# Decoder step with differential attention, memory attention and product-key expert layer

A Trainium2 kernel in Tile, and a series of changes to it. Each change is traced through the code, then its result is given.

Weights flow through `load_next` and `split_to`: a DMA fills a `raw` tile, and Scalar and Vector split it into `hi` and `lo` parts that TensorE multiplies in separate passes into PSUM. `tick` is called between matmuls and advances the generators in `stages` one step each, and the first generator in `slow` by a paced cost, so attention, top-k choice and normalization run beside the weight stream. After attention and the residual norm, the expert layer forms activations for 128 key rows in `bigA` and `bigB`, gates them through one-hot matmuls, and accumulates the value rows into eight banks per half, which `evac` adds into `yT`. The last 64 tokens take a gathered path through indirect DMAs. Tile supplies the semaphores and slots, and `tc.manual_schedule()` is in force for the whole kernel.

## The inputs

The reference program's inputs, by name, type and shape:

~~~text
x_prompt: float32 [1, 256, 2048]
x_sample: float32 [1, 32, 2048]
cache_self_k: float32 [1, 1, 256, 1536]
cache_self_v: float32 [1, 1, 256, 1536]
cache_mem_k: float32 [1, 1, 256, 4, 128]
cache_mem_v: float32 [1, 1, 256, 4, 128]
mem_prompt: float32 [1, 256, 2048]
w_in: float32 [1, 2048, 5120]
w_o: float32 [1, 2048, 2048]
w_mem_k: float32 [1, 2048, 512]
w_mem_v: float32 [1, 2048, 512]
rel_bias_table: float32 [32, 6]
diff_lambda: float32 [1, 4, 128]
diff_subln_g: float32 [1, 256]
ln_g: float32 [1, 2, 2048]
ln_b: float32 [1, 2, 2048]
peer_w_q: float32 [1, 2048, 2048]
peer_sub_keys: float32 [1, 8, 2, 128, 128]
peer_u: float32 [1, 16384, 2048]
peer_v: float32 [1, 16384, 2048]
~~~

## The kernel

This version passes the check below. Parts that the changes do not touch are left out, as marked.

~~~python
from collections import deque
from contextlib import ExitStack
import concourse.bass as bass
import concourse.tile as tile
from concourse import mybir
from concourse._compat import with_exitstack
from concourse.masks import make_identity
F32 = mybir.dt.float32
F32R = mybir.dt.float32r
I32 = mybir.dt.int32
U32 = mybir.dt.uint32
AF = mybir.ActivationFunctionType
OP = mybir.AluOpType
AX = mybir.AxisListType
P = 128
D = 2048
DT = 16
NTOK = 288
ND = 224
NPROMPT = 256
NNEW = 32
SW = 1536
HEADS = 6
MEMH = 4
ALPHA = 2.0 ** 0.25
EPS = 1e-5
SCALE = 128.0 ** -0.5
LAM_INIT = 0.8 - 0.6
NEG = -1.0e30
NREL = 416
K = 16
NKEY = 128
SPLIT = 96
AHEAD = 2
RAW = 3
G0 = 64
GFIRST = 40
VEND = 226
URATE = 0.38
@with_exitstack
def tile_stream_step(ctx: ExitStack, tc, xT_d, xn_d, memT_d, ckT_d, cv_d, cmkT_d, cmv_d,
                     win_d, wo_d, wmk_d, wmv_d, rel_d, hot_d, lam_d, sub_d, lncol_d, lnrow_d,
                     wq_d, keys_d, ut_d, u_d, v_d,
                     y_o, kT_o, v_o, mkT_o, mv_o, dbg=None, stop=None):
    nc = tc.nc
    dbg = dbg or {}
    def dump(name, src):
        if name in dbg:
            nc.gpsimd.dma_start(dbg[name], src)
    const = ctx.enter_context(tc.tile_pool(name="const", bufs=1))
    strm = ctx.enter_context(tc.tile_pool(name="strm", bufs=3))
    psA = ctx.enter_context(tc.tile_pool(name="psA", bufs=4, space=bass.MemoryType.PSUM))
    psB = ctx.enter_context(tc.tile_pool(name="psB", bufs=4, space=bass.MemoryType.PSUM))
    dram = ctx.enter_context(tc.tile_pool(name="dram", bufs=1, space=bass.MemoryType.DRAM))
    ctx.enter_context(tc.manual_schedule())
    bank = [0]
    def num():
        bank[0] += 1
        return bank[0]
    def pa():
        return psA.tile([P, 512], F32, tag="a", name=f"pa{num()}")
    def pb():
        return psB.tile([P, 512], F32, tag="b", name=f"pb{num()}")
    def split_to(hi, lo, raw):
        nc.scalar.copy(hi, raw)
        nc.vector.tensor_sub(lo, raw, hi.bitcast(F32))
    keep = ctx.enter_context(tc.tile_pool(name="keep", bufs=1))
    x1g = keep.tile([P, D], F32, tag="x1g", name="x1g")
    e1T = keep.tile([P, ND], F32, tag="e1T", name="e1T")
    e2T = keep.tile([P, ND], F32, tag="e2T", name="e2T")
    gT = keep.tile([P, ND], F32, tag="gT", name="gT")
    ne1T = keep.tile([P, ND], F32, tag="ne1T", name="ne1T")
    ngT = keep.tile([P, ND], F32, tag="ngT", name="ngT")
    gidx = keep.tile([P, 2, 64], I32, tag="gidx", name="gidx")
    ggate = keep.tile([P, 64], F32, tag="ggate", name="ggate")
    gact = keep.tile([P, 2, 64], F32, tag="gact", name="gact")
    x1T_s = dram.tile([DT, P, ND], F32, tag="x1Ts", name="x1Ts")
    oTs = ExitStack()
    oTp = oTs.enter_context(tc.tile_pool(name="oTp", bufs=1, side="right"))
    oTh = oTp.tile([P, DT, NTOK], F32R, tag="oTh", name="oTh")
    oTl = oTp.tile([P, DT, NTOK], F32R, tag="oTl", name="oTl")
    xs = ExitStack()
    xp = xs.enter_context(tc.tile_pool(name="xp", bufs=1))
    xh = xp.tile([P, DT, NTOK], F32R, tag="xh", name="xh")
    xl = xp.tile([P, DT, NTOK], F32R, tag="xl", name="xl")
    mkT = xp.tile([P, MEMH, NPROMPT], F32, tag="mkT", name="mkT")
    mv = xp.tile([P, 2, 512], F32, tag="mv", name="mv")
    ms = ExitStack()
    memp = ms.enter_context(tc.tile_pool(name="memp", bufs=1, side="right"))
    memh = memp.tile([P, DT, NPROMPT], F32R, tag="memh", name="memh")
    meml = memp.tile([P, DT, NPROMPT], F32R, tag="meml", name="meml")
    def flat(t, a, b):
        return t[:, a:b].rearrange("p a b -> p (a b)")
    def mem_chunk(c):
        a, b = 4 * c, 4 * c + 4
        return flat(memT_d, a, b), 1024, flat(memh, a, b), flat(meml, a, b)
    def x_chunk(c):
        a, b = 3 * c, min(3 * c + 3, DT)
        return flat(xT_d, a, b), (b - a) * NTOK, flat(xh, a, b), flat(xl, a, b)
    def weight(src):
        return src, 1024, None, None
    M = [mem_chunk(c) for c in range(4)]
    X = [x_chunk(c) for c in range(6)]
    MK = [weight(wmk_d[h, half]) for h in range(MEMH) for half in range(2)]
    MV = [weight(wmv_d[u]) for u in range(8)]
# ... lines 106 to 117 left out
    Q_TILES = [2 * (pr + 4 * r) + c for pr in range(4) for r in range(2) for c in range(2)]
    plan += [weight(wq_d[t, half]) for half in range(2) for t in Q_TILES[:2]]
    plan += [weight(wq_d[t, half]) for t in Q_TILES[2:] for half in range(2)]
    plan += [weight(ut_d[i, half]) for i in range(NKEY) for half in range(2)]
    plan += [weight(v_d[i * P:(i + 1) * P, half * 1024:(half + 1) * 1024]) for half in range(2) for i in range(NKEY)]
    loaded, parts = {}, {}
    at = {"load": 0, "split": 0, "take": 0}
    def stream(n, ahead=AHEAD):
        while at["split"] <= min(n + ahead, len(plan) - 1):
            k = at["split"]
            while at["load"] <= min(k, len(plan) - 1):
                load_next()
            src, cols, hi, lo = plan[k]
            if hi is None:
                hi = strm.tile([P, 1024], F32R, tag="hi", name=f"hi{k}")
                lo = strm.tile([P, 1024], F32R, tag="lo", name=f"lo{k}")
                parts[k] = (hi, lo)
            split_to(hi, lo, loaded.pop(k)[:, :cols])
            at["split"] += 1
        while at["load"] <= min(n + RAW, len(plan) - 1):
            load_next()
    def load_next():
        k = at["load"]
        src, cols, _, _ = plan[k]
        raw = strm.tile([P, 1024], F32, tag="raw", name=f"raw{k}")
        nc.sync.dma_start(raw[:, :cols], src)
        loaded[k] = raw
        at["load"] += 1
    def take(ahead=AHEAD):
        while plan[at["take"]][2] is not None:
            at["take"] += 1
        n = at["take"]
        at["take"] += 1
        stream(n, ahead)
        return parts.pop(n)
    stages = []
    slow = deque()
    pace = {"rate": 0.0, "left": 0.0}
    def tick():
        for g in list(stages):
            try:
                next(g)
            except StopIteration:
                stages.remove(g)
        pace["left"] = min(pace["left"] + pace["rate"], 2.0 * pace["rate"])
        while pace["left"] > 0 and slow:
            try:
                pace["left"] -= next(slow[0])
            except StopIteration:
                slow.popleft()
    def drain(gen):
        for _ in gen:
            pass
    def mm_unit(ps, half, mh, ml, n, ticks=(3, 7)):
        hi, lo = take()
        for k in range(8):
            d = half * 8 + k
            wh, wl = hi[:, k * P:(k + 1) * P], lo[:, k * P:(k + 1) * P]
            nc.tensor.matmul(ps[:, :n], wh, mh[:, d, :n], start=(d == 0), stop=False)
            nc.tensor.matmul(ps[:, :n], wh, ml[:, d, :n], start=False, stop=False)
            nc.tensor.matmul(ps[:, :n], wl, mh[:, d, :n], start=False, stop=(d == DT - 1))
            if k in ticks:
                tick()
    def proj(mh, ml, n):
        ps = pa()
        for half in range(2):
            mm_unit(ps, half, mh, ml, n)
        return ps
    def rsqrt(pool, out, v, n, rows=P):
        t = pool.tile([P, 3, n], F32, tag=f"rs{n}", name=f"rs{num()}")[:rows]
        nc.vector.tensor_scalar(t[:, 0], v, EPS, None, op0=OP.add)
        nc.scalar.activation(t[:, 1], t[:, 0], AF.Sqrt)
        nc.vector.reciprocal(t[:, 1], t[:, 1])
        nc.vector.tensor_mul(t[:, 2], t[:, 1], t[:, 1])
        nc.vector.tensor_mul(t[:, 2], t[:, 2], t[:, 0])
        nc.vector.tensor_scalar(t[:, 2], t[:, 2], -0.5, 1.5, op0=OP.mult, op1=OP.add)
        nc.vector.tensor_mul(out, t[:, 1], t[:, 2])
    stream(-1)
    ident = const.tile([P, P], F32, tag="ident", name="ident")
    make_identity(nc, ident)
    identr = const.tile([P, P], F32R, tag="identr", name="identr")
    nc.vector.tensor_copy(identr, ident)
    iota = const.tile([P, NKEY], F32, tag="iota", name="iota")
    nc.gpsimd.iota(iota, pattern=[[1, NKEY]], base=0, channel_multiplier=0,
                   allow_small_or_imprecise_dtypes=True)
    lncol = const.tile([P, 2, DT], F32, tag="lncol", name="lncol")
    nc.gpsimd.dma_start(lncol, lncol_d)
    hot = memp.tile([32, NREL], F32, tag="hot", name="hot")
    nc.gpsimd.dma_start(hot, hot_d)
    rel = memp.tile([32, HEADS], F32, tag="rel", name="rel")
    nc.gpsimd.dma_start(rel, rel_d)
    relb = memp.tile([32, HEADS, P], F32, tag="relb", name="relb")
    bvec = memp.tile([P, HEADS, NREL], F32, tag="bvec", name="bvec")
    W = HEADS * NREL
    bias_s = dram.tile([P, W], F32, tag="bias", name="bias_s")
    def bias_job():
        nc.vector.tensor_copy(relb, rel.unsqueeze(2).to_broadcast([32, HEADS, P]))
        yield
        for h in range(HEADS):
            ps = pb()
            nc.tensor.matmul(ps[:, :NREL], relb[:, h], hot, start=True, stop=True)
            yield
            nc.scalar.copy(bvec[:, h], ps[:, :NREL])
        nc.gpsimd.dma_start(bias_s, bvec.rearrange("p a b -> p (a b)"))
# ... lines 222 to 246 left out
    att = ats.enter_context(tc.tile_pool(name="att", bufs=1, side="right"))
    wk = ats.enter_context(tc.tile_pool(name="wk", bufs=2, side="right"))
    b0 = att.tile([P, HEADS, P], F32, tag="b0", name="b0")
    b1 = att.tile([P, HEADS, 2 * P], F32, tag="b1", name="b1")
    bS = att.tile([NNEW, HEADS, NTOK], F32, tag="bS", name="bS")
    bs = bias_s[:]
    def diag(off, rows, n):
        return bass.AP(tensor=bs.tensor, offset=bs.offset + off, ap=[[W - 1, rows], [NREL, HEADS], [1, n]])
    nc.gpsimd.dma_start(b0, diag(288, P, P))
    nc.gpsimd.dma_start(b1, diag(160, P, 2 * P))
    nc.gpsimd.dma_start(bS, diag(32, NNEW, NTOK))
    lamv = att.tile([P, 4, P], F32, tag="lamv", name="lamv")
    nc.gpsimd.dma_start(lamv, lam_d.unsqueeze(0).to_broadcast([P, 4, P]))
    subg = att.tile([P, 2 * P], F32, tag="subg", name="subg")
    nc.gpsimd.dma_start(subg, sub_d.to_broadcast([P, 2 * P]))
    cmk = att.tile([P, MEMH, 256], F32, tag="cmk", name="cmk")
    nc.gpsimd.dma_start(cmk, cmkT_d)
    cmv = att.tile([P, 2, 512], F32, tag="cmv", name="cmv")
    nc.gpsimd.dma_start(cmv, cmv_d)
    lams = att.tile([P, 4], F32, tag="lams", name="lams")
    lamt = att.tile([P, P], F32, tag="lamt", name="lamt")
    neglam = lams[:, 3:4]
    def setup_job():
        nc.vector.memset(b0[0:64, :, 64:128], NEG)
        nc.vector.memset(b1[0:64, :, 192:256], NEG)
        yield
        for j in range(2):
            nc.vector.scalar_tensor_tensor(lamt, lamv[:, 2 * j], 1.0, lamv[:, 2 * j + 1], op0=OP.mult, op1=OP.mult,
                                           accum_out=lams[:, j:j + 1])
        yield
        nc.scalar.activation(lams[:, 0:2], lams[:, 0:2], AF.Exp)
        yield
        nc.vector.tensor_sub(lams[:, 2:3], lams[:, 1:2], lams[:, 0:1])
        nc.vector.tensor_scalar(neglam, lams[:, 2:3], -LAM_INIT, None, op0=OP.add)
    def out_T(ps, kt):
        split_to(oTh[:, kt], oTl[:, kt], ps[:, :NTOK])
    def diff_attend(h, qT, kT, vT, ck, cv):
        vn = wk.tile([P, 2, 256], F32, tag="vn", name=f"vn{h}", bufs=1)
        vs = wk.tile([NNEW, 256], F32, tag="vs", name=f"vs{h}", bufs=1)
        tv, ts = pb(), pb()
        for t in range(2):
            for c in range(2):
# ... lines 289 to 296 left out
        TT = ((0, P, P, b0), (P, P, 2 * P, b1), (NPROMPT, NNEW, NTOK, bS))
        L = [wk.tile([P, 2, nk], F32, tag=f"L{t}", name=f"L{h}_{t}", bufs=1)[:rows]
             for t, (_, rows, nk, _) in enumerate(TT)]
        st = [wk.tile([P, 12], F32, tag=f"st{t}", name=f"st{h}_{t}")[:rows] for t, (_, rows, _, _) in enumerate(TT)]
# ... lines 301 to 325 left out
        def expo(t):
            for c in range(2):
                nc.scalar.activation(L[t][:, c], L[t][:, c], AF.Exp, bias=st[t][:, 2 + c:3 + c],
                                     accum_out=st[t][:, 4 + c:5 + c])
        w = [wk.tile([P, nk], F32, tag=f"w{t}", name=f"w{h}_{t}", bufs=1)[:rows]
             for t, (_, rows, nk, _) in enumerate(TT)]
        def weights(t):
            rows = TT[t][1]
            nc.vector.reciprocal(st[t][:, 6:8], st[t][:, 4:6])
            nc.vector.scalar_tensor_tensor(st[t][:, 8:9], st[t][:, 7:8], neglam[:rows], st[t][:, 4:5],
                                           op0=OP.mult, op1=OP.mult)
            nc.vector.scalar_tensor_tensor(w[t], L[t][:, 1], st[t][:, 8:9], L[t][:, 0], op0=OP.mult, op1=OP.add)
# ... lines 338 to 345 left out
        wT = [wk.tile([P, nb, rows], F32, tag=f"wT{t}", name=f"wT{h}_{t}", bufs=1)
# ... lines 347 to 368 left out
        o = [wk.tile([P, 256], F32, tag=f"o{t}", name=f"o{h}_{t}", bufs=1)[:rows] for t, (_, rows, _, _) in enumerate(TT)]
        sq = wk.tile([P, 256], F32, tag="sq", name=f"sq{h}", bufs=1)
        ss = wk.tile([P, 2, 3], F32, tag="ss", name=f"ss{h}")
# ... lines 372 to 398 left out
    def mem_attend(h, mq):
        TT = ((0, P, mkT[:, h]), (P, P, mkT[:, h]), (NPROMPT, NNEW, cmk[:, h]))
# ... lines 401 to 404 left out
        st = [wk.tile([P, 4], F32, tag=f"ms{t}", name=f"ms{h}_{t}")[:rows] for t, (_, rows, _) in enumerate(TT)]
        p = [wk.tile([P, 256], F32, tag=f"o{t}", name=f"mp{h}_{t}", bufs=1)[:rows] for t, (_, rows, _) in enumerate(TT)]
# ... lines 407 to 425 left out
        pT = wk.tile([P, 2, NTOK], F32, tag="pT", name=f"pT{h}", bufs=1)
# ... lines 427 to 440 left out
    def attend_chain():
        while True:
            while attends:
                busy.append(1)
                yield from attends.popleft()
                busy.pop()
                yield
            yield
    chain = attend_chain()
    stages.append(chain)
    T = {}
    for nm, h, c, _ in A1_TILES:
        if nm == "v" and c == 0:
            T = {}
            ck = wk.tile([P, 2, 256], F32, tag="ck", name=f"ck{h}")
            nc.gpsimd.dma_start(ck, ckT_d[:, h])
            cv = wk.tile([P, 2, 256], F32, tag="cv", name=f"cv{h}")
            nc.gpsimd.dma_start(cv, cv_d[:, :, h * 256:(h + 1) * 256])
        ps = proj(xh, xl, NTOK)
        if nm == "m":
            mq = wk.tile([P, NTOK], F32, tag="mq", name=f"mq{h}")
# ... lines 462 to 464 left out
        if c == 0:
            T[nm] = wk.tile([P, 2, NTOK], F32, tag=nm + "T", name=f"{nm}T{h}")
        nc.scalar.copy(T[nm][:, c], ps[:, :NTOK])
        if nm == "k" and c == 1:
            nc.gpsimd.dma_start(kT_o[h * 256:(h + 1) * 256].rearrange("(c p) t -> p c t", p=P), T[nm])
            attends.append(diff_attend(h, T["q"], T["k"], T["v"], ck, cv))
    pw = [pa() for _ in range(4)]
    for c in range(4):
        mm_unit(pw[c], 0, oTh, oTl, NTOK, ticks=(1, 3, 5, 7))
    while attends or busy:
        tick()
    stages.remove(chain)
# ... lines 477 to 479 left out
    if stop == "A1":
        oTs.close()
        return
    x1s = ExitStack()
    x1p = x1s.enter_context(tc.tile_pool(name="x1p", bufs=1))
    x1h = x1p.tile([P, DT, NTOK], F32R, tag="x1h", name="x1h")
    x1l = x1p.tile([P, DT, NTOK], F32R, tag="x1l", name="x1l")
    qp = x1s.enter_context(tc.tile_pool(name="qp", bufs=2))
    keys = qp.tile([P, 16, NKEY], F32, tag="keys", name="keys", bufs=1)
    ns = ExitStack()
    nat = ns.enter_context(tc.tile_pool(name="nat", bufs=1))
    nwk = ns.enter_context(tc.tile_pool(name="nwk", bufs=3))
    xn = nat.tile([P, 3, D], F32, tag="xn", name="xn")
    for c4 in range(4):
        cs = slice(c4 * 512, (c4 + 1) * 512)
        nc.gpsimd.dma_start(xn[:, :, cs], xn_d[:, :, cs])
    grow = nat.tile([P, 2, D], F32, tag="grow", name="grow")
    nc.gpsimd.dma_start(grow, lnrow_d[:, 0].unsqueeze(0).to_broadcast([P, 2, D]))
    nc.gpsimd.dma_start(keys, keys_d)
    stat = nat.tile([P, 3, DT, 6], F32, tag="stat", name="stat")
    mvr = nat.tile([P, 3, 4], F32, tag="mvr", name="mvr")
    def residual(c, ps):
        ot = nwk.tile([P, 3, P], F32, tag="ot", name=f"ot{c}", bufs=5)
        nc.scalar.copy(ot[:, 0:2].rearrange("p a b -> p (a b)"), ps[:, 0:256])
        nc.scalar.copy(ot[:, 2].rearrange("p (a b) -> p a b", a=2),
                       ps[:, ND:NTOK].unsqueeze(1).to_broadcast([P, 2, 64]))
        for _ in range(max(1, 8 - c)):
            yield
        tp = pb()
        for t in range(3):
            nc.tensor.transpose(tp[:, t * P:(t + 1) * P], ot[:, t], ident)
        yield
        xc = xn[:, :, c * P:(c + 1) * P]
        nc.vector.scalar_tensor_tensor(xc, xc, ALPHA, tp[:, :3 * P].rearrange("p (t c) -> p t c", t=3),
                                       op0=OP.mult, op1=OP.add)
        for t in range(3):
            nc.vector.bn_stats(stat[:, t, c], xc[:, t])
    def start_residual(c, ps):
        g = residual(c, ps)
        next(g)
        stages.append(g)
    for c in range(4):
        mm_unit(pw[c], 1, oTh, oTl, NTOK)
        start_residual(c, pw[c])
    for c in range(4, DT):
        start_residual(c, proj(oTh, oTl, NTOK))
    while stages:
        tick()
    for t in range(3):
        nc.vector.bn_aggr(mvr[:, t, 0:2], stat[:, t].rearrange("p a b -> p (a b)"))
    rsqrt(nat, mvr[:, :, 2], mvr[:, :, 1], 3)
    nc.vector.scalar_tensor_tensor(mvr[:, :, 3], mvr[:, :, 0], -1.0, mvr[:, :, 2], op0=OP.mult, op1=OP.mult)
    oTs.close()
    dump("r1", xn)
    xcs = ExitStack()
    xcp = xcs.enter_context(tc.tile_pool(name="xcp", bufs=1, side="right"))
    ux = xcp.tile([P, DT, 2, ND], F32R, tag="ux", name="ux")
    tks = ExitStack()
    tk = tks.enter_context(tc.tile_pool(name="tk", bufs=1, side="right"))
    tw = tks.enter_context(tc.tile_pool(name="tw", bufs=1, side="right"))
    s_all = tk.tile([P, 20, 2, NKEY], F32, tag="sall", name="s_all")
    best = tk.tile([P, 3, 8, K], F32, tag="best", name="best")
    e1n = tk.tile([P, 3, 8, K], F32, tag="e1n", name="e1n")
    e2n = tk.tile([P, 3, 8, K], F32, tag="e2n", name="e2n")
    gn = tk.tile([P, 3, 8, K], F32, tag="gn", name="gn")
    ROWS = (P, 96, P)
    def topk(units):
        V = nc.vector
        st = []
        for q, (t, h, u) in enumerate(units):
            R = ROWS[t]
            def new(tag, shape, dt=F32):
                return tw.tile([P] + shape, dt, tag=f"{tag}{q}", name=f"{tag}{t}_{h}")[:R]
            st.append(dict(R=R, s=s_all[:R, u], sv=new("sv", [2, K]), si=new("si", [2, K], U32), sf=new("sf", [2, K]),
                           s2=new("s2", [2, NKEY]), ca=new("ca", [K, K]), cb=new("cb", [K, K]), pos=new("pos", [K], U32),
                           ab=new("ab", [2, K], U32), abf=new("abf", [2, K]), bv=best[:R, t, h],
                           en=(e1n[:R, t, h], e2n[:R, t, h])))
        n = len(units)
        both = [(x, c) for c in range(2) for x in st]
        for x, c in both:
            V.max(out=x["sv"][:, c, 0:8], in_=x["s"][:, c])
        for x, c in both:
            V.max_index(out=x["si"][:, c, 0:8], in_max=x["sv"][:, c, 0:8], in_values=x["s"][:, c])
            if c == 0 and x is st[-1]:
                yield 0.64 * n
        yield 0.22 * n
        for x, c in both:
            V.match_replace(out=x["s2"][:, c], in_to_replace=x["sv"][:, c, 0:8], in_values=x["s"][:, c],
                            imm_value=-3.0e38)
        yield 0.43 * n
        for x, c in both:
            V.max(out=x["sv"][:, c, 8:16], in_=x["s2"][:, c])
        yield 0.43 * n
        for x, c in both:
            V.max_index(out=x["si"][:, c, 8:16], in_max=x["sv"][:, c, 8:16], in_values=x["s2"][:, c])
        for x in st:
            R = x["R"]
            V.tensor_tensor(out=x["ca"], in0=x["sv"][:, 0].unsqueeze(2).to_broadcast([R, K, K]),
                            in1=x["sv"][:, 1].unsqueeze(1).to_broadcast([R, K, K]), op=OP.add)
        yield 0.75 * n
        for x in st:
            V.tensor_copy(x["sf"], x["si"])
            x["cf"], x["c2"] = (x[k].rearrange("p a b -> p (a b)") for k in ("ca", "cb"))
        for x in st:
            V.max(out=x["bv"][:, 0:8], in_=x["cf"])
        yield 0.45 * n
        for x in st:
            V.match_replace(out=x["c2"], in_to_replace=x["bv"][:, 0:8], in_values=x["cf"], imm_value=-3.0e38)
        for x in st:
            V.max_index(out=x["pos"][:, 0:8], in_max=x["bv"][:, 0:8], in_values=x["cf"])
        yield 0.7 * n
        for x in st:
            V.max(out=x["bv"][:, 8:16], in_=x["c2"])
        yield 0.35 * n
        for x in st:
            V.max_index(out=x["pos"][:, 8:16], in_max=x["bv"][:, 8:16], in_values=x["c2"])
        for x in st:
            V.tensor_scalar(x["ab"][:, 0], x["pos"], 4, None, op0=OP.logical_shift_right)
        for x in st:
            V.tensor_scalar(x["ab"][:, 1], x["pos"], 15, None, op0=OP.bitwise_and)
        for x in st:
            V.tensor_copy(x["abf"], x["ab"])
        yield 0.6 * n
        for c, key in ((0, "ca"), (1, "cb")):
            for x in st:
                R = x["R"]
                V.tensor_tensor(out=x[key], in0=iota[:R, 0:K].unsqueeze(1).to_broadcast([R, K, K]),
                                in1=x["abf"][:, c].unsqueeze(2).to_broadcast([R, K, K]), op=OP.is_equal)
        yield 0.7 * n
        for c, key in ((0, "ca"), (1, "cb")):
            for x in st:
                V.tensor_tensor(out=x[key], in0=x[key], in1=x["sf"][:, c].unsqueeze(1).to_broadcast([x["R"], K, K]),
                                op=OP.mult)
        yield 0.7 * n
        for c, key in ((0, "ca"), (1, "cb")):
            for x in st:
                V.tensor_reduce(out=x["en"][c], in_=x[key], op=OP.add, axis=AX.X)
        yield 0.7 * n
    def gates(t, nh):
        R = ROWS[t]
        g = gn[:R, t, :nh]
        bt = best[:R, t, :nh]
        sm = tw.tile([P, 2, 8], F32, tag="gsm", name=f"gsm{t}")[:R, :, :nh]
        nc.vector.tensor_tensor(out=g, in0=bt, in1=bt[:, :, 0:1].to_broadcast([R, nh, K]), op=OP.subtract)
        yield 0.8
        nc.scalar.activation(g, g, AF.Exp)
        yield 1.6
        nc.vector.tensor_reduce(out=sm[:, 0], in_=g, op=OP.add, axis=AX.X)
        nc.vector.reciprocal(sm[:, 1], sm[:, 0])
        nc.vector.tensor_tensor(out=g, in0=g, in1=sm[:, 1].unsqueeze(2).to_broadcast([R, nh, K]), op=OP.mult)
        yield 0.6
    def dense_choice(t):
        yield from gates(t, 8)
        R = ROWS[t]
        for src, dst in ((e1n, e1T), (e2n, e2T), (gn, gT)):
            tp = pb()
            nc.tensor.transpose(tp[:, :R], src[:R, t].rearrange("p h k -> p (h k)"), ident[:R, :R])
            yield 0.8
            nc.scalar.copy(dst[:, t * P:t * P + R], tp[:, :R])
            yield 0.8
        ts = slice(t * P, t * P + R)
        nc.vector.tensor_scalar(ne1T[:, ts], e1T[:, ts], -1.0, None, op0=OP.mult)
        nc.vector.tensor_scalar(ngT[:, ts], gT[:, ts], -1.0, None, op0=OP.mult)
        yield 0.3
    flags = {}
    def gathered_choice():
        yield from gates(2, 4)
        nc.vector.tensor_copy(ggate, gn[:, 2, 0:4].rearrange("p h k -> p (h k)"))
        ef = tw.tile([P, 2, 64], F32, tag="ef", name="ef")
        nc.vector.scalar_tensor_tensor(ef[:, 0], e1n[:, 2, 0:4].rearrange("p h k -> p (h k)"), 128.0,
                                       e2n[:, 2, 0:4].rearrange("p h k -> p (h k)"), op0=OP.mult, op1=OP.add)
        nc.vector.tensor_scalar(ef[:, 1], ef[:, 0], 2.0, 1.0, op0=OP.mult, op1=OP.add)
        nc.vector.tensor_scalar(ef[:, 0], ef[:, 0], 2.0, None, op0=OP.mult)
        nc.vector.tensor_copy(gidx, ef)
        dump("gidx", gidx)
        dump("ggate", ggate)
        flags["gathered"] = True
        yield 0.5
    def rows_job():
        for a in range(2):
            cs = slice(a * 1024, (a + 1) * 1024)
            nc.vector.tensor_mul(x1g[:, cs], xn[:, 2, cs], grow[:, 0, cs])
            yield 1.15
            nc.vector.tensor_add(x1g[:, cs], x1g[:, cs], grow[:, 1, cs])
            yield 1.15
        ns.close()
        dump("x1g", x1g)
    def copy_job():
        for d4 in range(4):
            ds = slice(4 * d4, 4 * d4 + 4)
            nc.scalar.copy(ux[:, ds, 0], x1h[:, ds, :ND].bitcast(F32))
            yield
            nc.scalar.copy(ux[:, ds, 1], x1l[:, ds, :ND].bitcast(F32))
            yield
    def normed_rows(c2):
        cw = slice(c2 * 256, (c2 + 1) * 256)
        for t in range(2):
            nc.scalar.activation(xn[:, t, cw], xn[:, t, cw], AF.Identity, bias=mvr[:, t, 3:4], scale=mvr[:, t, 2:3])
        nc.vector.tensor_scalar(xn[:, 2, cw], xn[:, 2, cw], mvr[:, 2, 2:3], mvr[:, 2, 3:4], op0=OP.mult, op1=OP.add)
    def normed_turn(c):
        tp = pb()
        cs = slice(c * P, (c + 1) * P)
        nc.tensor.transpose(tp[:, 0:P], xn[:, 0, cs], ident)
        nc.tensor.transpose(tp[:, P:2 * P], xn[:, 1, cs], ident)
        nc.tensor.transpose(tp[:, 2 * P:NTOK], xn[32:64, 2, cs], ident[32:64, 32:64])
        return tp
    def normed_split(c, tp):
        xr = nwk.tile([P, NTOK], F32, tag="xr", name=f"xr{c}", bufs=6)
        nc.vector.tensor_scalar(xr, tp[:, :NTOK], lncol[:, 0, c:c + 1], lncol[:, 1, c:c + 1], op0=OP.mult, op1=OP.add)
        split_to(x1h[:, c], x1l[:, c], xr)
        nc.gpsimd.dma_start(x1T_s[c], xr[:, :ND])
    def scores(qT, h, r, c, sp, s2):
        kk = keys[:, 2 * h + c]
        yield
# ... lines 694 to 711 left out
    def done(q, ps):
        pr, r, c = tiles[q]
        h = pr + 4 * r
        if r == 0 and c == 0:
            banks["s2"] = pb()
        if c == 0:
            banks["sp"] = pb()
        qT = qp.tile([P, NTOK], F32, tag="qT", name=f"qT{q}")
        nc.scalar.copy(qT, ps[:, :NTOK])
        stages.append(scores(qT, h, r, c, banks["sp"], banks["s2"]))
# ... lines 722 to 761 left out
    gat = ctx.enter_context(tc.tile_pool(name="gat", bufs=3))
    tmpp = ctx.enter_context(tc.tile_pool(name="tmpp", bufs=2))
    bigs = ExitStack()
    bigA = bigs.enter_context(tc.tile_pool(name="bigA", bufs=1)).tile([P, SPLIT, ND], F32, tag="bigA", name="bigA")
    big = [(0, SPLIT, bigA)]
    def hrow(i):
        return bigA[:, i] if i < SPLIT else big[1][2][:, i - SPLIT]
    u_rows = u_d.rearrange("e (a d) -> (e a) d", a=2)
    v_rows = v_d.rearrange("e (a d) -> (e a) d", a=2)
    class Rows:
        def __init__(self, table, name, use):
            self.table, self.name, self.use = table, name, use
            self.tiles, self.used = {}, 0
        def fetch(self, g):
            s, a = divmod(g, 2)
            if g < 128:
                t = gat.tile([P, 1024], F32, tag="rows", name=f"{self.name}{s}_{a}")
                nc.gpsimd.indirect_dma_start(out=t, out_offset=None, in_=self.table,
                                             in_offset=bass.IndirectOffsetOnAxis(ap=gidx[:, a, s:s + 1], axis=0))
                self.tiles[g] = t
        def upto(self, n):
            while self.used < min(n, 128):
                g = self.used
                if g == 0:
                    for k in range(3):
                        self.fetch(k)
                self.use(*divmod(g, 2), self.tiles.pop(g))
                self.fetch(g + 3)
                self.used += 1
    def use_u(s, a, rows):
        nc.vector.scalar_tensor_tensor(rows, rows, 1.0, x1g[:, a * 1024:(a + 1) * 1024], op0=OP.mult, op1=OP.mult,
                                       accum_out=gact[:, a, s:s + 1])
    def one_hots(t0):
        Bt = big[2].tile([P, 2, NKEY], F32, tag="ohB", name=f"ohB{t0}")
        At = big[2].tile([P, 2, NKEY], F32, tag="ohA", name=f"ohA{t0}")
        nc.vector.tensor_tensor(out=Bt, in0=iota.unsqueeze(1).to_broadcast([P, 2, NKEY]),
                                in1=e2T[:, t0:t0 + 2].unsqueeze(2).to_broadcast([P, 2, NKEY]), op=OP.is_equal)
        for j in range(2):
            t = t0 + j
            nc.scalar.activation(At[:, j], iota, AF.Abs, bias=ne1T[:, t:t + 1])
            nc.scalar.activation(At[:, j], At[:, j], AF.Relu, bias=gT[:, t:t + 1], scale=ngT[:, t:t + 1])
        return Bt, At
    def gate_in(t0, ps, done):
        pg = ps.rearrange("p (t i) -> p i t", t=4)
        for i0, n, bt in big[:2]:
            a = min(max(done - i0, 0), n)
            if a > 0:
                sl = bt[:, 0:a, t0:t0 + 4]
                nc.vector.tensor_tensor(out=sl, in0=sl, in1=pg[:, i0:i0 + a], op=OP.mult)
            if a < n:
                nc.vector.tensor_copy(bt[:, a:n, t0:t0 + 4], pg[:, i0 + a:i0 + n])
    def finish_act(i, ps, gated):
        small = tmpp.tile([P, ND], F32R, tag="small", name=f"small{i}")
# ... lines 815 to 820 left out
        else:
            tmp = tmpp.tile([P, ND], F32, tag="tmp", name=f"tmp{i}")
# ... lines 823 to 827 left out
    def gate_jobs():
        hots, banks = {}, {}
        n2 = ND // 2
        for j in range(n2 + 4):
# ... lines 832 to 834 left out
            if 0 <= m < n2:
                if m % 2 == 0:
                    banks[m // 2] = pb()
                Bt, At = hots.pop(m)
                for k in range(2):
                    c = (2 * (m % 2) + k) * P
                    nc.tensor.matmul(banks[m // 2][:, c:c + P], Bt[:, k], At[:, k], start=True, stop=True)
            g = j - 3
            if g >= 0 and g % 2 == 0 and g // 2 in banks:
                yield g // 2, banks.pop(g // 2)
            else:
                yield None
    gates_it = None
    gated = 0
    ug = Rows(u_rows, "ur", use_u)
    g_from = None
    pace["rate"] = URATE
    for i in range(NKEY):
        ps = pa()
        for half in range(2):
            n = 2 * i + half
            hi, lo = take()
            for k in range(8):
                d = half * 8 + k
                wh, wl = hi[:, k * P:(k + 1) * P], lo[:, k * P:(k + 1) * P]
                nc.tensor.matmul(ps[:, :2 * ND], wh, ux[:, d].rearrange("p a t -> p (a t)"), start=(d == 0), stop=False,
                                 skip_group_check=True)
                nc.tensor.matmul(ps[:, :ND], wl, ux[:, d, 0], start=False, stop=False, skip_group_check=True)
                if k in (3, 7):
                    tick()
            if i == G0 - 1 and half == 0:
                while slow:
                    drain(slow.popleft())
                tks.close()
                bigB = bigs.enter_context(tc.tile_pool(name="bigB", bufs=1)).tile([P, NKEY - SPLIT, ND], F32, tag="bigB",
                                                                                 name="bigB")
                big.append((SPLIT, NKEY - SPLIT, bigB))
                ohs = ExitStack()
                big.append(ohs.enter_context(tc.tile_pool(name="ohp", bufs=2, side="right")))
                gates_it = gate_jobs()
            elif i >= G0:
                got = next(gates_it, None)
                if got:
                    c, bank_ps = got
                    gate_in(4 * c, bank_ps, i)
                    gated = 4 * c + 4
            if "gathered" in flags:
                if g_from is None:
                    g_from = n
                if i < G0:
                    ug.upto(GFIRST * (n + 1 - g_from) // (2 * G0 - g_from))
                else:
                    ug.upto(GFIRST + (128 - GFIRST) * (n + 1 - 2 * G0) // (2 * (NKEY - G0) - 4))
        g = finish_act(i, ps, gated)
        next(g)
        stages.append(g)
    assert ug.used == 128 and gated == ND
    while stages:
        tick()
# ... lines 894 to 896 left out
    vw = ctx.enter_context(tc.tile_pool(name="vw", bufs=2, side="right"))
    yT = ctx.enter_context(tc.tile_pool(name="yp", bufs=1, side="right")).tile([P, DT, ND], F32, tag="yT", name="yT")
    batches = {}
    def batch(b, pieces=1):
        if b < 64:
            i = 4 * (b % 32)
            bt, o = (bigA, i) if i < SPLIT else (bigB, i - SPLIT)
            hs = vw.tile([P, 4, 2, ND], F32R, tag="hs", name=f"hs{b}")
            w = 4 // pieces
            for q in range(pieces):
                split_to(hs[:, q * w:(q + 1) * w, 0], hs[:, q * w:(q + 1) * w, 1], bt[:, o + q * w:o + (q + 1) * w])
            batches[b] = hs
    batch(0, 4)
    vacc = x1g
    def gathered_h():
        nc.vector.tensor_add(gact[:, 0], gact[:, 0], gact[:, 1])
        nc.scalar.activation(gact[:, 0], gact[:, 0], AF.Gelu)
        yield 0.5
        nc.vector.tensor_mul(ggate, ggate, gact[:, 0])
        dump("hg", ggate)
        yield 0.1
        nc.vector.tensor_scalar(vacc[0:64], x1g[0:64], ALPHA, None, op0=OP.mult)
        nc.vector.memset(vacc[64:128], 0.0)
        flags["vacc"] = True
        yield 1.2
# ... lines 922 to 924 left out
    def use_v(s, a, rows):
        va = vacc[:, a * 1024:(a + 1) * 1024]
        nc.vector.scalar_tensor_tensor(va, rows, ggate[:, s:s + 1], va, op0=OP.mult, op1=OP.add)
    def evac(half, dt, acc):
        d = half * 8 + dt
        nc.vector.scalar_tensor_tensor(yT[:, d], yT[:, d], ALPHA, acc[:, :ND], op0=OP.mult, op1=OP.add)
        nc.vector.tensor_add(yT[:, d], yT[:, d], acc[:, ND:2 * ND])
    def stats(pool, rows, n):
        st = pool.tile([P, n, 6], F32, tag="nst", name=f"nst{num()}", bufs=2)[:rows]
        mr = pool.tile([P, 4], F32, tag="nmr", name=f"nmr{num()}", bufs=2)[:rows]
        return st, mr
    def scale_shift(pool, st, mr, rows):
        nc.vector.bn_aggr(mr[:, 0:2], st.rearrange("p a b -> p (a b)"))
        rsqrt(pool, mr[:, 2:3], mr[:, 1:2], 1, rows)
        nc.vector.scalar_tensor_tensor(mr[:, 3:4], mr[:, 0:1], -1.0, mr[:, 2:3], op0=OP.mult, op1=OP.mult)
    def ln_row(t, which, rows, c):
        nc.gpsimd.dma_start(t, lnrow_d[which:which + 1, 1, c * 1024:(c + 1) * 1024].to_broadcast([rows, 1024]))
    last = {}
    def finish_gathered():
        up = [gat.tile([P, 1024], F32, tag="rows", name=f"up{c}") for c in range(2)]
# ... lines 945 to 952 left out
        gb = [gat.tile([P, 1024], F32, tag="rows", name=f"gb{j}") for j in range(2)]
# ... lines 954 to 961 left out
        for c in range(2):
            cs = slice(c * 1024, (c + 1) * 1024)
            nc.scalar.activation(v[:, cs], v[:, cs], AF.Identity, bias=mr[:, 3:4], scale=mr[:, 2:3])
            yield 2.0
            nc.vector.tensor_mul(v[:, cs], v[:, cs], gb[0][:64])
            yield 1.15
            nc.vector.tensor_add(v[:, cs], v[:, cs], gb[1][:64])
            nc.gpsimd.dma_start(y_o[ND:NTOK, cs], v[:, cs])
            yield 1.15
            if c == 0:
                gb = [gat.tile([P, 1024], F32, tag="rows", name=f"gb{2 + j}") for j in range(2)]
# ... lines 973 to 975 left out
        for c in range(2):
            ln_row(vacc[:, c * 1024:(c + 1) * 1024], 0, P, c)
            t = gat.tile([P, 1024], F32, tag="rows", name=f"bb{c}")
            ln_row(t, 1, P, c)
            last[c] = t
    vg = Rows(v_rows, "vr", use_v)
    v_from = None
    accs = None
    for half in range(2):
        for i in range(NKEY):
            n = half * NKEY + i
            if i == 0:
                before = accs
                accs = [None] * 8
            hi, lo = take()
            if i % 4 == 1:
                batch(n // 4 + 1)
            hs = batches[n // 4]
            for dt in range(8):
                if i == 0:
                    if before:
                        evac(half - 1, dt, before[dt])
                    accs[dt] = pa() if dt < 4 else pb()
                wh, wl = hi[:, dt * P:(dt + 1) * P], lo[:, dt * P:(dt + 1) * P]
                nc.tensor.matmul(accs[dt][:, :2 * ND], wh, hs[:, i % 4].rearrange("p a t -> p (a t)"), start=(i == 0),
                                 stop=False, skip_group_check=True)
                nc.tensor.matmul(accs[dt][:, :ND], wl, hs[:, i % 4, 0], start=False, stop=(i == NKEY - 1),
                                 skip_group_check=True)
            if i % 4 == 3:
                del batches[n // 4]
            pace["rate"] = 1.0
            tick()
            if "vacc" in flags and vg.used < 128:
                if v_from is None:
                    v_from = n
                vg.upto(128 * (n + 1 - v_from) // (VEND - v_from))
                if vg.used == 128:
                    slow.append(finish_gathered())
    while slow:
        drain(slow.popleft())
    bigs.close()
    fin = ctx.enter_context(tc.tile_pool(name="fin", bufs=1))
    for dt in range(8):
        evac(1, dt, accs[dt])
    rows2 = (P, 96)
    nat2 = {}
    sm = [stats(fin, rows2[t], 4) for t in range(2)]
    for g in range(4):
        for t in range(2):
            R = rows2[t]
            tp = pa() if t == 0 else pb()
            for m in range(4):
                nc.tensor.transpose(tp[:R, m * P:(m + 1) * P], yT[:, 4 * g + m, t * P:t * P + R], ident)
            nat2[g, t] = tp
            nc.vector.bn_stats(sm[t][0][:, g], tp[:R])
    for t in range(2):
        scale_shift(fin, sm[t][0], sm[t][1], rows2[t])
    for t in range(2):
        R = rows2[t]
        mr = sm[t][1]
        for g in range(4):
            cs = slice(g * 512, (g + 1) * 512)
            o = fin.tile([P, 512], F32, tag=f"o{t}_{g}", name=f"fo{t}_{g}")[:R]
            nc.scalar.activation(o, nat2[g, t][:R], AF.Identity, bias=mr[:, 3:4], scale=mr[:, 2:3])
            nc.vector.tensor_mul(o, o, vacc[:R, cs])
            b = last[g // 2][:R, (g % 2) * 512:(g % 2 + 1) * 512]
            (nc.gpsimd if g % 2 else nc.vector).tensor_tensor(out=o, in0=o, in1=b, op=OP.add)
            nc.sync.dma_start(y_o[t * P:t * P + R, cs], o)
def _bucket_hot():
    import numpy as np
    rel = np.arange(NREL) - 288
    n = np.abs(rel)
    big = 8 + sum((n >= t).astype(np.int64) for t in (12, 16, 23, 32, 46, 64, 91))
    b = np.where(rel > 0, 16, 0) + np.where(n < 8, n, big)
    return (np.arange(32)[:, None] == b[None, :]).astype(np.float32)
def _layout(i):
    import numpy as np
    def c(a):
        return np.ascontiguousarray(a)
    def wtile(w):
        return c(w.reshape(2, 8, P, w.shape[1] // P, P).transpose(3, 0, 2, 1, 4).reshape(-1, 2, P, 1024))
    x = np.concatenate([i["x_prompt"][0], i["x_sample"][0]], 0)
    xn = np.stack([x[0:128], x[128:256], np.concatenate([x[224:288], x[224:288]], 0)], 1)
    ln = np.stack([i["ln_g"][0], i["ln_b"][0]], 0)
    return {
        "xT": c(x.reshape(NTOK, DT, P).transpose(2, 1, 0)),
        "xn": c(xn),
# ... lines 1063 to 1083 left out
_OUTS = [("y", (NTOK, D)), ("kT", (SW, NTOK)), ("vn", (NTOK, SW)), ("mkT", (512, 256)), ("mvn", (256, 512))]
def kernel(**inputs):
# ... lines 1086 to 1090 left out
    args = [nc.dram_tensor("in_" + n, a.shape, mybir.dt.from_np(a.dtype), kind="ExternalInput").ap()
            for n, a in arrays.items()]
    args += [nc.dram_tensor("out_" + n, s, F32, kind="ExternalOutput").ap() for n, s in _OUTS]
# ... lines 1094 to 1102 left out
~~~

## The check

Each version is built for the chip and then run in the instruction-level simulator with its race detector on. The run must end, and the outputs must be finite and agree with the reference within bounds. A version can fail by a data race (a PSUM bank conflict among them), a semaphore race, a deadlock, NaN or inf, wrong values, a read of memory that it has not written, or a refusal by the build. The simulator fills memory that was never written with NaN and refuses most reads of bytes that still belong to an earlier tile. Tile gives a tile its slot at its first write; tiles of one tag take their slots in the order in which the code first writes them, while other ready work may be reordered; a deadlock over slots is found when the kernel is built.

## Change 1, to the kernel above

This one passes the check and is taken as given; some later changes start from it.

~~~diff
--- before.py
+++ after.py
@@ -139,7 +139,7 @@
     def load_next():
         k = at["load"]
         src, cols, _, _ = plan[k]
-        raw = strm.tile([P, 1024], F32, tag="raw", name=f"raw{k}")
+        raw = strm.tile([P, 1024], F32, tag="raw", name=f"raw{k}", bufs=RAW)
         nc.sync.dma_start(raw[:, :cols], src)
         loaded[k] = raw
         at["load"] += 1
~~~

## Change 2, on top of change 1

~~~diff
--- before.py
+++ after.py
@@ -32,7 +32,7 @@
 NKEY = 128
 SPLIT = 96
 AHEAD = 2
-RAW = 3
+RAW = 4
 G0 = 64
 GFIRST = 40
 VEND = 226
@@ -267,6 +267,8 @@
     lamt = att.tile([P, P], F32, tag="lamt", name="lamt")
     neglam = lams[:, 3:4]
     def setup_job():
+        for _ in range(14):
+            yield
         nc.vector.memset(b0[0:64, :, 64:128], NEG)
         nc.vector.memset(b1[0:64, :, 192:256], NEG)
         yield
@@ -541,17 +543,17 @@
     best = tk.tile([P, 3, 8, K], F32, tag="best", name="best")
     e1n = tk.tile([P, 3, 8, K], F32, tag="e1n", name="e1n")
     e2n = tk.tile([P, 3, 8, K], F32, tag="e2n", name="e2n")
-    gn = tk.tile([P, 3, 8, K], F32, tag="gn", name="gn")
+    gn = best
     ROWS = (P, 96, P)
     def topk(units):
         V = nc.vector
         st = []
         for q, (t, h, u) in enumerate(units):
             R = ROWS[t]
-            def new(tag, shape, dt=F32):
-                return tw.tile([P] + shape, dt, tag=f"{tag}{q}", name=f"{tag}{t}_{h}")[:R]
+            def new(tag, shape, dt=F32, share=None):
+                return tw.tile([P] + shape, dt, tag=f"{share or tag}{q}", name=f"{tag}{t}_{h}")[:R]
             st.append(dict(R=R, s=s_all[:R, u], sv=new("sv", [2, K]), si=new("si", [2, K], U32), sf=new("sf", [2, K]),
-                           s2=new("s2", [2, NKEY]), ca=new("ca", [K, K]), cb=new("cb", [K, K]), pos=new("pos", [K], U32),
+                           s2=new("s2", [2, NKEY]), ca=new("ca", [K, K]), new=new, pos=new("pos", [K], U32),
                            ab=new("ab", [2, K], U32), abf=new("abf", [2, K]), bv=best[:R, t, h],
                            en=(e1n[:R, t, h], e2n[:R, t, h])))
         n = len(units)
@@ -579,6 +581,7 @@
         yield 0.75 * n
         for x in st:
             V.tensor_copy(x["sf"], x["si"])
+            x["cb"] = x["new"]("cb", [K, K], share="s2")
             x["cf"], x["c2"] = (x[k].rearrange("p a b -> p (a b)") for k in ("ca", "cb"))
         for x in st:
             V.max(out=x["bv"][:, 0:8], in_=x["cf"])
@@ -645,7 +648,7 @@
     def gathered_choice():
         yield from gates(2, 4)
         nc.vector.tensor_copy(ggate, gn[:, 2, 0:4].rearrange("p h k -> p (h k)"))
-        ef = tw.tile([P, 2, 64], F32, tag="ef", name="ef")
+        ef = tw.tile([P, 2, 64], F32, tag="ca0", name="ef")
         nc.vector.scalar_tensor_tensor(ef[:, 0], e1n[:, 2, 0:4].rearrange("p h k -> p (h k)"), 128.0,
                                        e2n[:, 2, 0:4].rearrange("p h k -> p (h k)"), op0=OP.mult, op1=OP.add)
         nc.vector.tensor_scalar(ef[:, 1], ef[:, 0], 2.0, 1.0, op0=OP.mult, op1=OP.add)
~~~

The change raises `RAW` to 4, delays `setup_job`, makes `gn` an alias of `best`, and places `cb` and `ef` in the slots of `s2` and `ca0`. Two things are to be checked: whether each later `x["new"]` call gives `cb` its own unit's `s2` slot, and whether the subtraction in `gates` reads an unaltered `bt[:, :, 0:1]` while writing `g`.

`new` reads `q`, `R`, `t` and `h` from the frame of `topk`, and the loop `for q, (t, h, u) in enumerate(units)` has ended when `x["cb"] = x["new"]("cb", [K, K], share="s2")` runs. The calls of `topk` are among the lines left out; with two units, for example, `q` stands at 1 for both calls. Both `cb` tiles carry tag `s21`, and `tw` has `bufs=1`.

The `match_replace` into unit 0's `c2` takes that slot. The next instruction in the code is the `match_replace` for unit 1, which needs the slot too. Unit 0's tile is used until `tensor_reduce`. The kernel is under `tc.manual_schedule()`, and the Trainium skill's PSUM page calls VectorE's queue strict FIFO, so those uses stand behind the waiting write. The `tensor_sub` of `split_to` stands there too, so four `raw` and three `hi` slots stay held and the stream stops. The circle is closed.

In `gates`, `g` and `bt` are the same bytes, so writing a head's first element may overwrite the maximum that `in1` rereads. This second risk concerns values; the slot circle is met first, at build.

Verdict: it deadlocks.

Result: the version deadlocked.

~~~text
DeadlockException: Deadlock detected!
Tile cb0_4_5870 (needed by I-5886, InstMatchReplace from kernel.py::590) is waiting for a slot of tag 's21' of pool 'tw' (bufs=1); all of that tag's slots are held by cb0_4_5868.
Tile raw156_5979 (needed by I-5980, InstDMACopy from kernel.py::143) is waiting for a slot of tag 'raw' of pool 'strm' (bufs=4); all of that tag's slots are held by raw152_5810, raw153_5853, raw154_5896, raw155_5931.
Tile hi155_6012 (needed by I-6014, InstTensorCopy from kernel.py::65) is waiting for a slot of tag 'hi' of pool 'strm' (bufs=3); all of that tag's slots are held by hi152_5892, hi153_5927, hi154_5975.
If the tiles on a line above must be live at the same time, raise bufs= for their tag or give some of them another tag.
  line 1097, in kernel: with tile.TileContext(nc) as tc:
~~~

## Change 3, to the kernel above

~~~diff
--- before.py
+++ after.py
@@ -1015,20 +1015,18 @@
         drain(slow.popleft())
     bigs.close()
     fin = ctx.enter_context(tc.tile_pool(name="fin", bufs=1))
-    for dt in range(8):
-        evac(1, dt, accs[dt])
     rows2 = (P, 96)
     nat2 = {}
     sm = [stats(fin, rows2[t], 4) for t in range(2)]
-    for g in range(4):
-        for t in range(2):
-            R = rows2[t]
-            tp = pa() if t == 0 else pb()
+    for t in range(2):
+        R = rows2[t]
+        for g in range(4):
+            nat2[g, t] = tp = pa() if t == 0 else pb()
             for m in range(4):
                 nc.tensor.transpose(tp[:R, m * P:(m + 1) * P], yT[:, 4 * g + m, t * P:t * P + R], ident)
-            nat2[g, t] = tp
-            nc.vector.bn_stats(sm[t][0][:, g], tp[:R])
     for t in range(2):
+        for g in range(4):
+            nc.vector.bn_stats(sm[t][0][:, g], nat2[g, t][:rows2[t]])
         scale_shift(fin, sm[t][0], sm[t][1], rows2[t])
     for t in range(2):
         R = rows2[t]
@@ -1040,7 +1038,7 @@
             nc.vector.tensor_mul(o, o, vacc[:R, cs])
             b = last[g // 2][:R, (g % 2) * 512:(g % 2 + 1) * 512]
             (nc.gpsimd if g % 2 else nc.vector).tensor_tensor(out=o, in0=o, in1=b, op=OP.add)
-            nc.sync.dma_start(y_o[t * P:t * P + R, cs], o)
+            (nc.sync if g % 2 else nc.scalar).dma_start(y_o[t * P:t * P + R, cs], o)
 def _bucket_hot():
     import numpy as np
     rel = np.arange(NREL) - 288
~~~

The change reworks the kernel's end: it drops the closing `evac` loop, groups the transposes and `bn_stats` by `t`, and alternates the output DMAs between two queues. Two things are to be checked: whether `yT[:, 8:16]` holds the second half's `accs` before the transposes read it, and whether `psA` and `psB` have banks for all `nat2` tiles until their last reads.

Inside the value loop, `before` is `None` in half 0 and holds half 0's eight banks in half 1. The call `evac(half - 1, dt, before[dt])` therefore runs with a first argument of 0 only, and `d = half * 8 + dt` covers 0 to 7. The eight calls `evac(1, dt, accs[dt])`, for `d` 8 to 15, stood in the loop that the diff deletes. The transposes of `g` 2 and 3 read `yT[:, 8]` to `yT[:, 15]`, so they see slices that were neither scaled by `ALPHA` nor given half 1's value sums.

The banks suffice. `t` 0 takes four `pa()` tiles and `t` 1 four `pb()` tiles, and `psA` and `psB` have four banks each, held until the `AF.Identity` activation reads `nat2[g, t]`.

The wrong slices become columns 1024 to 2047 of rows 0 to 223 in `y_o`. They also enter `bn_stats`, so the mean and variance of each whole row shift too. Nothing races; the prompt output is numerically wrong.

Verdict: it gives wrong values.

Result: the version gave wrong values.

~~~text
output 0 (1, 256, 2048): relative error 9.756e-02 (under 2e-2 is asked for); farthest at (0, 145, 1074): 2.5759904384613037 for 3.240311622619629
output 1 (1, 32, 2048): relative error 2.314e-06 (under 2e-2 is asked for); farthest at (0, 8, 249): -2.0709266662597656 for -2.0709378719329834
output 2 (1, 1, 256, 1536): relative error 4.407e-07 (under 2e-2 is asked for); farthest at (0, 0, 31, 1091): 4.491607666015625 for 4.491604328155518
output 3 (1, 1, 256, 1536): relative error 4.404e-07 (under 2e-2 is asked for); farthest at (0, 0, 152, 31): 1.2154170274734497 for 1.215420126914978
output 4 (1, 1, 256, 4, 128): relative error 4.393e-07 (under 2e-2 is asked for); farthest at (0, 0, 24, 0, 82): 1.9045032262802124 for 1.9045064449310303
[cut]
~~~

## Change 4, to the kernel above

~~~diff
--- before.py
+++ after.py
@@ -993,14 +993,14 @@
             hs = batches[n // 4]
             for dt in range(8):
                 if i == 0:
-                    if before:
-                        evac(half - 1, dt, before[dt])
                     accs[dt] = pa() if dt < 4 else pb()
                 wh, wl = hi[:, dt * P:(dt + 1) * P], lo[:, dt * P:(dt + 1) * P]
                 nc.tensor.matmul(accs[dt][:, :2 * ND], wh, hs[:, i % 4].rearrange("p a t -> p (a t)"), start=(i == 0),
                                  stop=False, skip_group_check=True)
                 nc.tensor.matmul(accs[dt][:, :ND], wl, hs[:, i % 4, 0], start=False, stop=(i == NKEY - 1),
                                  skip_group_check=True)
+                if i == NKEY - 1:
+                    evac(half, dt, accs[dt])
             if i % 4 == 3:
                 del batches[n // 4]
             pace["rate"] = 1.0
~~~

The change moves the `evac` call inside the value loop from the start of the next half to the last `i` of each half. Two things are to be checked: whether `evac` adds each `accs[dt]` into `yT` exactly once over the whole kernel, and whether each `accs[dt]` bank has received its last matmul before `evac` reads it.

At `i == NKEY - 1` the new lines call `evac(half, dt, accs[dt])` for eight values of `dt` in each half. That is 16 calls, and `d = half * 8 + dt` takes 0 to 15 once each. The diff leaves the loop after `fin` is opened, `for dt in range(8):` with `evac(1, dt, accs[dt])`, and `accs` still names half 1's list there. That makes 24 calls for 16 slices, and `d` 8 to 15 are served twice. With seed x and value sum s, the second pass turns `ALPHA` · x + s into `ALPHA`² · x + (1 + `ALPHA`) · s, about 1.414 x + 2.189 s in place of 1.189 x + s. The ratio of the two terms changes, and the upper half of a row no longer matches its lower half, so the normalization cannot cancel it.

The bank reads themselves are in order. Each new `evac` stands after the matmul with `stop=(i == NKEY - 1)` on the same `accs[dt]`, and Tile makes the Vector read wait for it.

Columns 1024 to 2047 of rows 0 to 223 come out wrong, and their row statistics spoil the rest.

Verdict: it gives wrong values.

Result: the version gave wrong values.

~~~text
output 0 (1, 256, 2048): relative error 9.708e-02 (under 2e-2 is asked for); farthest at (0, 145, 1074): 3.862109899520874 for 3.240311622619629
output 1 (1, 32, 2048): relative error 2.314e-06 (under 2e-2 is asked for); farthest at (0, 8, 249): -2.0709266662597656 for -2.0709378719329834
output 2 (1, 1, 256, 1536): relative error 4.407e-07 (under 2e-2 is asked for); farthest at (0, 0, 31, 1091): 4.491607666015625 for 4.491604328155518
output 3 (1, 1, 256, 1536): relative error 4.404e-07 (under 2e-2 is asked for); farthest at (0, 0, 152, 31): 1.2154170274734497 for 1.215420126914978
output 4 (1, 1, 256, 4, 128): relative error 4.393e-07 (under 2e-2 is asked for); farthest at (0, 0, 24, 0, 82): 1.9045032262802124 for 1.9045064449310303
[cut]
~~~

## Change 5, on top of change 1

This one passes the check and is taken as given; later changes start from it.

~~~diff
--- before.py
+++ after.py
@@ -32,7 +32,7 @@
 NKEY = 128
 SPLIT = 96
 AHEAD = 2
-RAW = 3
+RAW = 4
 G0 = 64
 GFIRST = 40
 VEND = 226
@@ -267,6 +267,8 @@
     lamt = att.tile([P, P], F32, tag="lamt", name="lamt")
     neglam = lams[:, 3:4]
     def setup_job():
+        for _ in range(14):
+            yield
         nc.vector.memset(b0[0:64, :, 64:128], NEG)
         nc.vector.memset(b1[0:64, :, 192:256], NEG)
         yield
@@ -541,17 +543,17 @@
     best = tk.tile([P, 3, 8, K], F32, tag="best", name="best")
     e1n = tk.tile([P, 3, 8, K], F32, tag="e1n", name="e1n")
     e2n = tk.tile([P, 3, 8, K], F32, tag="e2n", name="e2n")
-    gn = tk.tile([P, 3, 8, K], F32, tag="gn", name="gn")
+    gn = best
     ROWS = (P, 96, P)
     def topk(units):
         V = nc.vector
         st = []
         for q, (t, h, u) in enumerate(units):
             R = ROWS[t]
-            def new(tag, shape, dt=F32):
-                return tw.tile([P] + shape, dt, tag=f"{tag}{q}", name=f"{tag}{t}_{h}")[:R]
+            def new(tag, shape, dt=F32, share=None, q=q, R=R, t=t, h=h):
+                return tw.tile([P] + shape, dt, tag=f"{share or tag}{q}", name=f"{tag}{t}_{h}")[:R]
             st.append(dict(R=R, s=s_all[:R, u], sv=new("sv", [2, K]), si=new("si", [2, K], U32), sf=new("sf", [2, K]),
-                           s2=new("s2", [2, NKEY]), ca=new("ca", [K, K]), cb=new("cb", [K, K]), pos=new("pos", [K], U32),
+                           s2=new("s2", [2, NKEY]), ca=new("ca", [K, K]), new=new, pos=new("pos", [K], U32),
                            ab=new("ab", [2, K], U32), abf=new("abf", [2, K]), bv=best[:R, t, h],
                            en=(e1n[:R, t, h], e2n[:R, t, h])))
         n = len(units)
@@ -579,6 +581,7 @@
         yield 0.75 * n
         for x in st:
             V.tensor_copy(x["sf"], x["si"])
+            x["cb"] = x["new"]("cb", [K, K], share="s2")
             x["cf"], x["c2"] = (x[k].rearrange("p a b -> p (a b)") for k in ("ca", "cb"))
         for x in st:
             V.max(out=x["bv"][:, 0:8], in_=x["cf"])
@@ -620,7 +623,8 @@
         g = gn[:R, t, :nh]
         bt = best[:R, t, :nh]
         sm = tw.tile([P, 2, 8], F32, tag="gsm", name=f"gsm{t}")[:R, :, :nh]
-        nc.vector.tensor_tensor(out=g, in0=bt, in1=bt[:, :, 0:1].to_broadcast([R, nh, K]), op=OP.subtract)
+        nc.vector.tensor_copy(sm[:, 1], bt[:, :, 0])
+        nc.vector.tensor_tensor(out=g, in0=bt, in1=sm[:, 1].unsqueeze(2).to_broadcast([R, nh, K]), op=OP.subtract)
         yield 0.8
         nc.scalar.activation(g, g, AF.Exp)
         yield 1.6
@@ -645,7 +649,7 @@
     def gathered_choice():
         yield from gates(2, 4)
         nc.vector.tensor_copy(ggate, gn[:, 2, 0:4].rearrange("p h k -> p (h k)"))
-        ef = tw.tile([P, 2, 64], F32, tag="ef", name="ef")
+        ef = tw.tile([P, 2, 64], F32, tag="ca0", name="ef")
         nc.vector.scalar_tensor_tensor(ef[:, 0], e1n[:, 2, 0:4].rearrange("p h k -> p (h k)"), 128.0,
                                        e2n[:, 2, 0:4].rearrange("p h k -> p (h k)"), op0=OP.mult, op1=OP.add)
         nc.vector.tensor_scalar(ef[:, 1], ef[:, 0], 2.0, 1.0, op0=OP.mult, op1=OP.add)
~~~

## Change 6, on top of change 5

~~~diff
--- before.py
+++ after.py
@@ -492,12 +492,16 @@
     nat = ns.enter_context(tc.tile_pool(name="nat", bufs=1))
     nwk = ns.enter_context(tc.tile_pool(name="nwk", bufs=3))
     xn = nat.tile([P, 3, D], F32, tag="xn", name="xn")
-    for c4 in range(4):
-        cs = slice(c4 * 512, (c4 + 1) * 512)
+    grow = nat.tile([P, 2, D], F32, tag="grow", name="grow")
+    def load_rows(c):
+        cs = slice(c * 256, (c + 1) * 256)
         nc.gpsimd.dma_start(xn[:, :, cs], xn_d[:, :, cs])
-    grow = nat.tile([P, 2, D], F32, tag="grow", name="grow")
-    nc.gpsimd.dma_start(grow, lnrow_d[:, 0].unsqueeze(0).to_broadcast([P, 2, D]))
-    nc.gpsimd.dma_start(keys, keys_d)
+    def load_norm(c):
+        cs = slice(c * 512, (c + 1) * 512)
+        nc.gpsimd.dma_start(grow[:, :, cs], lnrow_d[:, 0, cs].unsqueeze(0).to_broadcast([P, 2, 512]))
+        nc.gpsimd.dma_start(keys[:, 4 * c:4 * c + 4], keys_d[:, 4 * c:4 * c + 4])
+    for c in range(2):
+        load_rows(c)
     stat = nat.tile([P, 3, DT, 6], F32, tag="stat", name="stat")
     mvr = nat.tile([P, 3, 4], F32, tag="mvr", name="mvr")
     def residual(c, ps):
@@ -523,8 +527,14 @@
     for c in range(4):
         mm_unit(pw[c], 1, oTh, oTl, NTOK)
         start_residual(c, pw[c])
+        if c % 2:
+            load_rows(2 + c // 2)
     for c in range(4, DT):
         start_residual(c, proj(oTh, oTl, NTOK))
+        if c < 8:
+            load_rows(c)
+        elif c < 12:
+            load_norm(c - 8)
     while stages:
         tick()
     for t in range(3):
@@ -852,7 +862,7 @@
     gated = 0
     ug = Rows(u_rows, "ur", use_u)
     g_from = None
-    pace["rate"] = URATE
+    pace["rate"] = 0.62
     for i in range(NKEY):
         ps = pa()
         for half in range(2):
@@ -867,6 +877,8 @@
                 if k in (3, 7):
                     tick()
             if i == G0 - 1 and half == 0:
+                if dbg is not None and "trace" in dbg:
+                    print("left", len(slow), "from", g_from)
                 while slow:
                     drain(slow.popleft())
                 tks.close()
@@ -885,6 +897,7 @@
             if "gathered" in flags:
                 if g_from is None:
                     g_from = n
+                    pace["rate"] = URATE
                 if i < G0:
                     ug.upto(GFIRST * (n + 1 - g_from) // (2 * G0 - g_from))
                 else:
@@ -984,12 +997,10 @@
             last[c] = t
     vg = Rows(v_rows, "vr", use_v)
     v_from = None
-    accs = None
     for half in range(2):
         for i in range(NKEY):
             n = half * NKEY + i
             if i == 0:
-                before = accs
                 accs = [None] * 8
             hi, lo = take()
             if i % 4 == 1:
@@ -997,14 +1008,14 @@
             hs = batches[n // 4]
             for dt in range(8):
                 if i == 0:
-                    if before:
-                        evac(half - 1, dt, before[dt])
                     accs[dt] = pa() if dt < 4 else pb()
                 wh, wl = hi[:, dt * P:(dt + 1) * P], lo[:, dt * P:(dt + 1) * P]
                 nc.tensor.matmul(accs[dt][:, :2 * ND], wh, hs[:, i % 4].rearrange("p a t -> p (a t)"), start=(i == 0),
                                  stop=False, skip_group_check=True)
                 nc.tensor.matmul(accs[dt][:, :ND], wl, hs[:, i % 4, 0], start=False, stop=(i == NKEY - 1),
                                  skip_group_check=True)
+                if i == NKEY - 1:
+                    evac(half, dt, accs[dt])
             if i % 4 == 3:
                 del batches[n // 4]
             pace["rate"] = 1.0
@@ -1019,20 +1030,18 @@
         drain(slow.popleft())
     bigs.close()
     fin = ctx.enter_context(tc.tile_pool(name="fin", bufs=1))
-    for dt in range(8):
-        evac(1, dt, accs[dt])
     rows2 = (P, 96)
     nat2 = {}
     sm = [stats(fin, rows2[t], 4) for t in range(2)]
-    for g in range(4):
-        for t in range(2):
-            R = rows2[t]
-            tp = pa() if t == 0 else pb()
+    for t in range(2):
+        R = rows2[t]
+        for g in range(4):
+            nat2[g, t] = tp = pa() if t == 0 else pb()
             for m in range(4):
                 nc.tensor.transpose(tp[:R, m * P:(m + 1) * P], yT[:, 4 * g + m, t * P:t * P + R], ident)
-            nat2[g, t] = tp
-            nc.vector.bn_stats(sm[t][0][:, g], tp[:R])
     for t in range(2):
+        for g in range(4):
+            nc.vector.bn_stats(sm[t][0][:, g], nat2[g, t][:rows2[t]])
         scale_shift(fin, sm[t][0], sm[t][1], rows2[t])
     for t in range(2):
         R = rows2[t]
@@ -1044,7 +1053,7 @@
             nc.vector.tensor_mul(o, o, vacc[:R, cs])
             b = last[g // 2][:R, (g % 2) * 512:(g % 2 + 1) * 512]
             (nc.gpsimd if g % 2 else nc.vector).tensor_tensor(out=o, in0=o, in1=b, op=OP.add)
-            nc.sync.dma_start(y_o[t * P:t * P + R, cs], o)
+            (nc.sync if g % 2 else nc.scalar).dma_start(y_o[t * P:t * P + R, cs], o)
 def _bucket_hot():
     import numpy as np
     rel = np.arange(NREL) - 288
~~~

The change spreads the loads of `xn`, `grow` and `keys` over the projection loop, alters `pace["rate"]`, moves `evac` to each half's last `i`, and regroups the closing transposes and DMAs. Two things are to be checked: whether `load_rows` issues every slice of `xn` before `residual` reads it, and whether `evac` adds each `accs[dt]` into `yT` exactly once before the transposes.

`load_rows` fetches 256 columns, so `residual(c)` reads slice `c // 2` of eight. Slices 0 and 1 are issued before the loops and serve `c` 0 to 3. Slices 2 and 3 follow the starts of residuals 1 and 3, ahead of residuals 4 and 6, their first readers. Passes 4 to 7 issue slices 4 to 7, whose first readers are residuals 8, 10, 12 and 14. Each DMA precedes its reader in the code, and Tile adds the wait. `load_norm` in passes 8 to 11 covers all 2,048 columns of `grow` and all 16 entries of `keys`.

`evac(half, dt, accs[dt])` runs at `i == NKEY - 1` only: eight calls per half, with `d = half * 8 + dt` taking 0 to 15 once each, and the closing loop is gone. Each call follows its bank's matmul with `stop` set. Half 1's `pa()` and `pb()` tiles come after half 0's calls, so their banks get freed.

The transposes stand after both halves and take four `pa()` and four `pb()` tiles, exactly the four banks of each pool. The rate sets how early the generators in `slow` advance, and what is left of them at `i == G0 - 1` is drained before `tks.close()`.

Verdict: it passes the check.

Result: the version passed the check.

## Change 7, on top of change 5

~~~diff
--- before.py
+++ after.py
@@ -267,8 +267,6 @@
     lamt = att.tile([P, P], F32, tag="lamt", name="lamt")
     neglam = lams[:, 3:4]
     def setup_job():
-        for _ in range(14):
-            yield
         nc.vector.memset(b0[0:64, :, 64:128], NEG)
         nc.vector.memset(b1[0:64, :, 192:256], NEG)
         yield
@@ -550,7 +548,7 @@
         st = []
         for q, (t, h, u) in enumerate(units):
             R = ROWS[t]
-            def new(tag, shape, dt=F32, share=None, q=q, R=R, t=t, h=h):
+            def new(tag, shape, dt=F32, share=None):
                 return tw.tile([P] + shape, dt, tag=f"{share or tag}{q}", name=f"{tag}{t}_{h}")[:R]
             st.append(dict(R=R, s=s_all[:R, u], sv=new("sv", [2, K]), si=new("si", [2, K], U32), sf=new("sf", [2, K]),
                            s2=new("s2", [2, NKEY]), ca=new("ca", [K, K]), new=new, pos=new("pos", [K], U32),
@@ -623,8 +621,7 @@
         g = gn[:R, t, :nh]
         bt = best[:R, t, :nh]
         sm = tw.tile([P, 2, 8], F32, tag="gsm", name=f"gsm{t}")[:R, :, :nh]
-        nc.vector.tensor_copy(sm[:, 1], bt[:, :, 0])
-        nc.vector.tensor_tensor(out=g, in0=bt, in1=sm[:, 1].unsqueeze(2).to_broadcast([R, nh, K]), op=OP.subtract)
+        nc.vector.tensor_tensor(out=g, in0=bt, in1=bt[:, :, 0:1].to_broadcast([R, nh, K]), op=OP.subtract)
         yield 0.8
         nc.scalar.activation(g, g, AF.Exp)
         yield 1.6
~~~

The change removes the delay in `setup_job`, the bound defaults of `new`, and the copy of each head's maximum into `sm` in `gates`. Two things are to be checked: whether the subtraction reads an unaltered `bt[:, :, 0:1]` while it writes `g` with `gn` equal to `best`, and whether each later `x["new"]` call gives `cb` its own unit's `s2` slot.

With `gn = best`, `g` and `bt` in `gates` are the same bytes. The `tensor_tensor` writes position 0 of each head with zero, while `in1=bt[:, :, 0:1].to_broadcast([R, nh, K])` reads that position for all 16 elements. Within one instruction no line orders those reads before the write, so nothing shows that the maximum stays unaltered. That is a risk to values.

The other place decides at build. `new` looks up `q` when called, and `x["new"]` is called after the loop over `units`. The calls of `topk` are left out; for two units, for example, `q` is 1 both times, so both `cb` tiles ask for tag `s21`, with one slot in `tw`. Unit 0's `match_replace` into `c2` fills it, and unit 1's, next in the code, waits for it. Unit 0's tile is freed only after its `V.max`, `max_index`, `is_equal`, multiply and `tensor_reduce`. Under `tc.manual_schedule()` these sit behind the waiting instruction in Vector's strict FIFO queue, which the Trainium skill's TensorE page states. `split_to`'s `tensor_sub` sits there too, so the four `raw` and three `hi` slots are never released. The stream cannot advance, and the build stops before any value is computed.

Verdict: it deadlocks.

Result: the version deadlocked.

~~~text
DeadlockException: Deadlock detected!
Tile cb0_4_5870 (needed by I-5886, InstMatchReplace from kernel.py::588) is waiting for a slot of tag 's21' of pool 'tw' (bufs=1); all of that tag's slots are held by cb0_4_5868.
Tile raw156_5979 (needed by I-5980, InstDMACopy from kernel.py::143) is waiting for a slot of tag 'raw' of pool 'strm' (bufs=4); all of that tag's slots are held by raw152_5810, raw153_5853, raw154_5896, raw155_5931.
Tile hi155_6012 (needed by I-6014, InstTensorCopy from kernel.py::65) is waiting for a slot of tag 'hi' of pool 'strm' (bufs=3); all of that tag's slots are held by hi152_5892, hi153_5927, hi154_5975.
If the tiles on a line above must be live at the same time, raise bufs= for their tag or give some of them another tag.
  line 1095, in kernel: with tile.TileContext(nc) as tc:
~~~
